# A change to a kernel

A Trainium2 kernel in raw Bass. Each change is traced through the code before it is run; then its result is given, and at the end why.

## The inputs

From the reference program:

~~~python
D_MODEL = 1024
BATCH = 1
SEQ = 512
DEPTH = 2
CHUNK = 64
D_MIX = D_MODEL
A_WIDTH = D_MIX // 4
A_HEADS = 4
A_HEAD_DIM = A_WIDTH // A_HEADS
A_BLOCK = 128
POOL_WINDOWS = (2, 4, 8, 16)
B_WIDTH = D_MIX // 4
B_GROUP_DIM = B_WIDTH // len(POOL_WINDOWS)
C_WIDTH = D_MIX - A_WIDTH - B_WIDTH
C_HEADS = 8
C_HEAD_DIM = C_WIDTH // C_HEADS
ROPE_BASE = 10000.0
IN_COLS = 2 * A_WIDTH + B_WIDTH + 4 * C_WIDTH
D_FF = ((8 * D_MODEL // 3 + 127) // 128) * 128
CONV_WIDTH = 3
EPS = 1e-6
DEPTH_2 = 1
D_RNN = D_MODEL // 2
RNN_BLOCKS = 8
RNN_BLOCK = D_RNN // RNN_BLOCKS
CONV_WIDTH_2 = 4
LRU_C = 8.0
N_HEADS = 8
HEAD_DIM = 64
N_KV = 2
REP = N_HEADS // N_KV
D_ATT = N_HEADS * HEAD_DIM
CMP_LEN = 32
CMP_STRIDE = 16
CMP_HIDDEN = 256
SLC_BLOCK = 64
SLC_TOPK = 16
WINDOW = 512
Q_BLOCK = 64
D_FF_2 = 4 * D_MODEL
NEG = -1e30
FORCED = 1e4
_drawn_inputs = setup_inputs
def setup_inputs(seed=0):
    out = dict(first_inputs(seed))
    for name, value in second_inputs(seed + 1).items():
        if name != "x":
            out[name + "_2"] = value
    return out
def setup_inputs(seed=0):
    import zlib
    import numpy as np
    out = dict(_drawn_inputs(seed))
    spreads = {}
    factors = {'a_vnorm_g': 5.748, 'lru_ba_2': 56.751, 'lru_bx_2': 25.725, 'cmp_pos_k_2': 8.0}
    for name, (base, spread) in spreads.items():
        noise = np.random.default_rng([zlib.crc32(name.encode()), seed]).standard_normal(out[name].shape)
        drawn = base * np.exp(spread * noise) if base else spread * noise
        out[name] = __import__('jax').numpy.asarray(drawn.astype(out[name].dtype))
    for name, factor in factors.items():
        out[name] = (out[name] * factor).astype(out[name].dtype)
    return out
~~~

## The kernel

This version passes the check below. Parts that the changes do not touch are left out, as marked.

~~~python
import numpy as np
import concourse.bass as bass
from concourse import mybir
from contextlib import ExitStack
F32 = mybir.dt.float32
F32R = mybir.dt.float32r
ALU = mybir.AluOpType
ACT = mybir.ActivationFunctionType
AX = mybir.AxisListType
P = 128
S = 512
D = 1024
KT = D // P
LAYERS = 2
NT = S // P
DFF = 2816
GRP = 2 * P
NG = DFF // GRP
DFF2 = 4096
NG2 = DFF2 // GRP
HD = 64
# ... lines 22 to 25 left out
RING = 3
ADA_SLABS = 24
W_IN, W_OUT = 11, 4
MLP0 = W_IN + W_OUT
LAYER_SLABS = MLP0 + 3 * NG
# ... lines 31 to 38 left out
PC_CONV, PC_CONVN = 48, 16 * NG
PC_FINAL = PC_CONV + LAYERS * PC_CONVN
# ... lines 41 to 46 left out
PC_RCONV = PC_POSTMLP + 8
# ... lines 48 to 74 left out
def constants():
# ... lines 76 to 91 left out
    half = HD // 2
# ... lines 93 to 102 left out
    for first in range(2):
# ... lines 104 to 118 left out
def build(nc, weights, ada, params, xin, wsT, bsb_in, bw_in, cst1, cst2, gatew, w2k, w2v_in, lruw, yout):
    ctx = ExitStack()
    with ctx:
# ... lines 122 to 126 left out
        def keep(name, shape, dt=F32):
            t = at(name, shape, dt, top[0])
            top[0] += -(-size(shape) // 32) * 32
            return t
        def sem(name):
            return ctx.enter_context(nc.semaphore(name))
# ... lines 133 to 143 left out
        eps = keep("eps", [P, 1])
        std = keep("std", [P, S])
# ... lines 146 to 151 stand in the diff
        ident = keep1[:, 0:P]
        ones = keep1[:, P:2 * P]
# ... lines 154 to 167 left out
        va = keep("va", [P, NT, GRP])
        sqb = at("sqb", [P, 2, S], F32, va_at)
        y = at("y", [P, 4, S], F32, va_at)
        st_at = top[0]
        xb = keep("xb", [P, NT, GRP])
# ... lines 173 to 190 left out
        adab = at("adab", [P, 8, GRP], F32, va_at + 8192)
# ... lines 192 to 216 left out
        sqb2 = at("sqb2", [P, 2, S], F32, kcv_at)
        nt2 = at("nt2", [P, 2, S], F32, kcv_at + 4096)
# ... lines 219 to 236 left out
        ymix = at("ymix", [P, KT, S], F32, big)
# ... lines 238 to 243 left out
        ps = ctx.enter_context(nc.psum_tensor("ps", [P, 8, S], F32))
        def bank(b):
            return ps[:, b, :]
# ... lines 247 to 257 left out
        lru_exp = sem("lru_exp")
        lru_step = sem("lru_step")
# ... lines 260 to 265 stand in the diff
        ws_masked = sem("ws_masked")
        fm_evac, tm_evac = sem("fm_evac"), sem("tm_evac")
# ... lines 268 to 273 left out
        mix_hi, mix_split = sem("mix_hi"), sem("mix_split")
# ... lines 275 to 280 left out
        half_done, mix_added = sem("half_done"), sem("mix_added")
# ... lines 282 to 285 left out
        ada_loaded, ada_done, ada_evac = sem("ada_loaded"), sem("ada_done"), sem("ada_evac")
        ada_term, ada_summed = sem("ada_term"), sem("ada_summed")
        xf_ready = sem("xf_ready")
# ... lines 289 to 306 left out
        sq4_ready, sq4_used, std4_ready, rstd4_ready = sem("sq4_ready"), sem("sq4_used"), sem("std4_ready"), sem("rstd4_ready")
        nt4_ready, nh4_ready, nl4_ready = sem("nt4_ready"), sem("nh4_ready"), sem("nl4_ready")
# ... lines 309 to 320 left out
        def col(i, n=1):
            return prm[:, i:i + n] if isinstance(i, int) else prm[:, bass.ds(i, n)]
# ... lines 323 to 377 left out
        def _(pe):
# ... lines 379 to 385 left out
            def slab_fm(n, s, b0, fresh=None, half=None, kts=tuple(range(KT)), start=True, stop=True):
                pe.wait_ge(slab_split, n + 1)
                order = [(m, i) for m in range(2) for i in range(len(kts))]
                if fresh is not None:
                    order.sort(key=lambda o: o[1])
                for m, i in order:
                    if fresh is not None and m == 0:
                        pe.wait_ge(fresh[0], fresh[1] + i + 1)
                    kt = kts[i]
                    w = slice(kt * GRP + m * P, kt * GRP + m * P + P)
                    last = product(bank(b0 + m), wh[:, s, w], wl[:, s, w], xh[:, kt, :], xl[:, kt, :],
                                   start and i == 0, stop and i == len(kts) - 1)
                    if half is not None and m == 0 and i == len(kts) - 1:
                        last.then_inc(half, 1)
                if stop:
                    last.then_inc(slab_used, 1)
            def slab_tm(n, s, b0):
                pe.wait_ge(slab_split, n + 1)
                for i in range(NT):
                    out = ps[:, b0 + i // 2, (i % 2) * GRP:(i % 2 + 1) * GRP]
                    tok = slice(i * P, (i + 1) * P)
                    for kt in range(KT):
# ... lines 408 to 417 stand in the diff
                pe.wait_ge(sq_ready, nk * KT + KT)
                pe.matmul(bank(7), ones, buf[:, 1, :], start=False, stop=True).then_inc(sum_done, 1)
            def ada_part(a):
                past(pe, ada_summed, a + 1)
                past(pe, ada_evac, a)
                for m in range(2):
                    last = pe.matmul(ps[:, 7, m:m + 1], ada_acc[:, m * P:(m + 1) * P], ones[:, 0:1], start=True, stop=True)
# ... lines 425 to 427 left out
            with pe.Fori(0, LAYERS) as l:
                n0 = l * LAYER_SLABS
# ... lines 430 to 434 left out
                for c in range(W_IN):
                    if c >= 2:
                        evacuated(c - 2)
                    if c in fm_slabs:
                        slab_fm(n0 + c, c % RING, 2 * (c % 2), fresh=(nl_ready, l * 2 * KT) if c == 0 else None)
# ... lines 440 to 444 left out
                    if c == 1:
                        pe.wait_ge(rstd_ready, l * 2 + 1)
# ... lines 447 to 449 left out
                    if c in (5, 7):
                        src, o = (q, 0) if c == 5 else (k, 4)
# ... lines 452 to 454 left out
                        for i in range(4):
                            if o:
                                pe.wait_ge(rope_part, l * 8 + i + 1)
                            pe.matmul(bank(4 + i), rot, src[:, i, :], start=True, stop=True).then_inc(rot_ready, 1)
# ... lines 459 to 480 left out
                with pe.Fori(0, 2) as it:
# ... lines 482 to 499 left out
                    pe.wait_ge(mix_split, l * 8 + 4)
# ... lines 501 to 517 left out
                others, turned = (0, 1, 2, 3), tuple(4 + i for i in turn_order)
                bank0 = [2 * ((W_IN + w) % 2) for w in range(W_OUT)]
                pe.wait_ge(mix_split, l * 8 + 4)
                slab_fm(n0 + W_IN, W_IN % RING, bank0[0], kts=others, stop=False)
                for t in range(2):
                    pe.wait_ge(gsq_ready, l * 4 + t + 3)
# ... lines 524 to 531 stand in the diff
                def up(j, n, s, fresh=None):
                    past(pe, up_scaled, l * 4 * NG + j * 4)
                    slab_fm(n, s, 0, fresh)
                    if fresh is not None:
                        sum_added(l * 2 + 1, l * 2 + 1, sqb)
                    slab_fm(n + 1, (s + 1) % RING, 2)
                def down(j, par, n, s):
# ... lines 539 to 541 left out
                    for o in range(KT):
                        if o >= 3:
                            past(pe, ffn_added, l * 8 * NG + j * 8 + o - 2)
                        for kt in range(2):
                            w = slice(kt * D + o * P, kt * D + o * P + P)
                            last = product(bank(4 + o % 3), wh[:, s, w], wl[:, s, w], ah[:, par, kt, :], al[:, par, kt, :],
                                           kt == 0, kt == 1)
                        last.then_inc(down_done if o < KT - 1 else slab_used, 1)
                up(0, n0 + MLP0, MLP0 % RING, fresh=(nl_ready, l * 2 * KT + KT))
                ada_part(l * NG)
                with pe.Fori(0, (NG - 1) // 2) as it:
                    for v in range(2):
                        j = it * 2 + (1 + v)
                        n = n0 + it * 6 + (MLP0 + 2 + 3 * v)
                        up(j, n, (MLP0 + 2) % RING)
                        down(it * 2 + v, v, n + 2, (MLP0 + 4) % RING)
# ... lines 558 to 565 stand in the diff
                n = B2 + c
                if evacs[c]:
# ... lines 568 to 572 left out
                else:
                    slab_fm(n, n % RING, 2 * (c % 2), fresh=(nl_ready, 4 * KT) if c == 0 else None)
# ... lines 575 to 602 left out
            for kv in range(2):
                for part in range(2):
# ... lines 605 to 616 left out
                    if kv == 0 and part == 0:
                        pe.wait_ge(proj2_evac, 7)
                        for i in range(4):
                            pe.wait_ge(sq4_ready, i + 1)
                            pe.matmul(bank(0), ones, rr[:, i, :], start=(i == 0), stop=(i == 3)).then_inc(sq4_used, 1)
# ... lines 622 to 635 left out
            pe.wait_ge(std4_ready, 1)
# ... lines 637 to 696 left out
            pe.wait_ge(nl4_ready, 4)
            slab_fm(WO2, WO2 % RING, 0, kts=(0, 1), stop=False)
# ... lines 699 to 714 stand in the diff
            def down2(g, par, n, s):
                past(pe, act2_split, g * 2 + 2)
                pe.wait_ge(slab_split, n + 1)
                past(pe, y2_added, g * 8)
                for o in range(KT):
                    if o >= 4:
                        past(pe, y2_added, g * 8 + o - 3)
                    for kt in range(2):
                        w = slice(kt * D + o * P, kt * D + o * P + P)
# ... lines 724 to 726 left out
            up2(0, FF0, FF0 % RING, fresh=(nl_ready, 5 * KT))
            with pe.Fori(0, (NG2 - 1) // 3) as it:
                for v in range(3):
                    n = it * 6 + (FF0 + 1 + 2 * v)
# ... lines 731 to 737 stand in the diff
                act.sem_inc(s, 1)
            act.dma_start(prm[:, :], params).then_inc(params_loaded, 16)
# ... lines 740 to 747 left out
            def square(nk, i, buf, src, alone=None, th=None):
                if i >= 2 and alone is not None:
                    act.wait_ge(sq_used, alone * KT + i - 1)
# ... lines 751 to 762 stand in the diff
                    act.activation(xh[:, i, :], buf[:, i % 2, :], ACT.Identity, bias=mod[:, shift + i:shift + i + 1])\
                       .then_inc(nh_ready, 1)
            def high_x(i, gain):
                act.activation(xh[:, i, :], x[:, i, :], ACT.Copy, scale=gain).then_inc(nh_ready, 1)
            act.wait_ge(params_loaded, 16)
            act.activation(silu_c[:, :], col(PC_C, KT), ACT.Silu).then_inc(silu_c_ready, 1)
            act.wait_ge(lru_step, 1)
            act.activation(lru_c[:, 1, :], lru_c[:, 0, :], ACT.Exp, scale=-1.0).then_inc(lru_exp, 1)
            act.wait_ge(eps_set, 1)
            high(0, 0, 0)
            for i in range(KT):
                if i % (KT // 2) == 0:
                    act.wait_ge(x_loaded[i // (KT // 2)], 16)
                square(0, i, sqb, x, th=0)
            for dst, src in ((t1[:, :], cst1[:, C1_KEEP:C1_N]), (bsb[:, :, :], bsb_in), (bw[:, :, :], bw_in)):
                act.dma_start(dst, src).then_inc(tables_loaded, 16)
            with act.Fori(0, LAYERS) as l:
                n0 = l * LAYER_SLABS
                n3 = l * (LAYER_SLABS // RING)
                for i in range(KT):
                    high_x(i, col(l * PC_LN + (PC_L + i)))
                high(n0 + 2, 2, n3)
                root(th=l * 2)
                for c in range(W_IN):
# ... lines 787 to 793 left out
                    if c == 1:
                        act.wait_ge(rt_done, l + 1)
                        act.activation(rtok[:, :], ps[:, 7, 0:NT], ACT.Copy).then_inc(rt_ready, 1)
                        act.wait_ge(rt_ready, l + 1)
                    if c in (1, 2, 7, 8):
                        for i in range(NT):
                            src = ps[:, b0 + i // 2, (i % 2) * GRP:(i % 2 + 1) * GRP]
# ... lines 801 to 807 left out
                    if c == 1:
# ... lines 809 to 813 left out
                        act.activation(vss[:, 1, :], vss[:, 0, :], ACT.Sqrt, bias=eps[:, :], scale=1.0 / GRP).then_inc(vstd_ready, 1)
# ... lines 815 to 824 left out
                for j in range(2):
                    act.wait_ge(yb_ready, l * 2 + j + 1)
                    act.activation(xh[:, 2 + j, :], bank(4 + j), ACT.Copy, scale=col(l * PC_LN + (PC_L + 10 + j))).then_inc(mix_hi, 1)
# ... lines 828 to 841 left out
                for t in range(2):
                    act.wait_ge(gr_ready, l * 4 + t + 1)
                    act.activation(ya[:, t, :], ya[:, t, :], ACT.Sqrt).then_inc(gsd_ready, 1)
# ... lines 845 to 847 left out
                for turn, i in enumerate(turn_order):
                    if turn == 2:
                        for t in range(2):
                            act.wait_ge(gr_ready, l * 4 + t + 3)
                            act.activation(gsq[:, t, :], gsq[:, t, :], ACT.Sqrt).then_inc(gsd_ready, 1)
# ... lines 853 to 873 left out
                def conv_tap(r, j):
                    c = l * PC_CONVN + j * 16 + (PC_CONV + r * 4)
                    past(act, up_scaled, l * 4 * NG + j * 4 + r + 1)
                    act.activation(cv[:, r, :], upb[:, r, :], ACT.Identity, bias=col(c + 3), scale=col(c + 2)).then_inc(cv_init, 1)
# ... lines 878 to 892 left out
                mlp_step(0, n0, n3, MLP0, 0)
                with act.Fori(0, (NG - 1) // 2) as it:
                    for v in range(2):
                        j = it * 2 + (1 + v)
                        base, thirds, c = n0 + it * 6, n3 + it * 2, MLP0 + 2 + 3 * v
# ... lines 898 to 900 left out
                        ahead(c + 2, base, thirds)
# ... lines 902 to 908 stand in the diff
            for t in range(ADA_SLABS - LAYERS * NG):
                act.dma_start(adab_tail[:, t, :, :].rearrange("p k c -> p (k c)"), ada[LAYERS * NG + t, :, :]).then_inc(ada_loaded, 16)
# ... lines 911 to 917 stand in the diff
            high(B2 + 2, (B2 + 2) % RING, (B2 + 2) // RING)
# ... lines 919 to 921 left out
            for c in range(CMP0 - B2):
# ... lines 923 to 925 left out
                for m in range(2):
# ... lines 927 to 932 left out
                    elif c in (3, 4):
                        i = 2 * (c - 3) + m
                        act.activation(cx[:, i, :], bank(b0 + m), ACT.Identity, bias=col(PC_RCONV + 5 * i + 4),
                                       scale=col(PC_RCONV + 5 * i + 3)).then_inc(cx_init, 1)
                    elif c in (5, 6):
                        last = act.activation(gg[:, 2 * (c - 5) + m, :], bank(b0 + m), ACT.Gelu_apprx_tanh)
                    else:
                        last = act.activation(q2[:, 2 * (c - 7) + m, :], bank(b0 + m), ACT.Copy, scale=-HD ** -0.5)
                if c not in (3, 4):
                    last.then_inc(proj2_evac, 1)
                if c == 2:
                    act.wait_ge(zeroed, 1)
                    for kv in range(2):
                        for g in range(2):
# ... lines 947 to 949 left out
                            act.activation(kkh[:, kv, g, S:S + 31:2], col(PC_POS + 16 * kv, 16), ACT.Copy).then_inc(kkh_ready, 1)
# ... lines 951 to 955 left out
                if c == 6:
                    act.wait_ge(sig_ready, 8)
                    act.wait_ge(lru_step, 15)
                    for i in range(4):
                        act.activation(mm[:, i, :], rr[:, i, :], ACT.Tanh, scale=lru_c[:, 5, i:i + 1]).then_inc(th_ready, 1)
                    act.wait_ge(th_ready, 4)
                    for i in range(4):
                        act.activation(rr[:, i, :], rr[:, i, :], ACT.Exp, scale=lru_c[:, 4, i:i + 1]).then_inc(decay_ready, 1)
                    for i in range(4):
                        act.activation(mm[:, i, :], mm[:, i, :], ACT.Sqrt, scale=-1.0).then_inc(sqrt_ready, 1)
                after(n)
            act.wait_ge(gate_ready, 1)
            act.activation(gates[:, :, :].rearrange("p i c -> p (i c)"), ps[:, 4, 0:NT * 24], ACT.Sigmoid).then_inc(gates_sig, 1)
# ... lines 969 to 971 left out
            act.wait_ge(sq4_used, 4)
            act.activation(std[:, :], bank(0), ACT.Sqrt, bias=eps[:, :], scale=2.0 / D).then_inc(std4_ready, 1)
            for kv in range(2):
                for part in range(2):
                    if part == 0 and kv == 1:
                        for i in range(4):
                            act.wait_ge(nt4_ready, i + 1)
# ... lines 979 to 986 left out
                for m in range(2):
                    for g in range(2):
                        act.activation(hid[:, kv, m, g, 0:N_CMP], ps[:, 2 + 4 * kv + m, g * CMPC:g * CMPC + N_CMP],
                                       ACT.Gelu_apprx_tanh, bias=hbias[:, 2 * kv + m:2 * kv + m + 1]).then_inc(hid_ready, 1)
# ... lines 991 to 995 left out
            def attend(r, first):
                def stage(g):
                    h = slice(HD * g, HD * g + HD)
                    act.activation(qc[h, g, :], cols(q2_f[h, :], r * S, S), ACT.Copy)
                    act.activation(tsl[:, g, :], alibi, ACT.Copy, scale=cols(slopes, r + 4 * g, 1)).then_inc(staged2, 1)
                def exps(U):
# ... lines 1002 to 1006 left out
                    else:
                        act.activation(pb[:, U % 3, 0:P], pb[:, U % 3, 0:P], ACT.Exp, scale=-1.0).then_inc(exp_done, 1)
# ... lines 1009 to 1022 left out
                for U in range(18):
# ... lines 1024 to 1026 left out
                    if U == 3 and first:
# ... lines 1028 to 1030 left out
                    if U == 5 and not first:
# ... lines 1032 to 1045 left out
            for i in range(4):
                if i >= 2:
# ... lines 1048 to 1055 stand in the diff
            for w in range(4):
                n = WO2 + w
                used(n)
                for m in range(2):
                    act.activation(ymix[:, 2 * w + m, :], bank(2 * (w % 2) + m), ACT.Copy).then_inc(y_ready, 1)
                for m in range(2):
                    act.wait_ge(y_ready, 2 * w + m + 1)
# ... lines 1063 to 1073 stand in the diff
                used(n)
                past(act, ab_ready, g * 2)
# ... lines 1076 to 1081 left out
                if n_s is not None:
# ... lines 1083 to 1094 left out
                used(n + 1)
                after(n + 1)
# ... lines 1097 to 1103 stand in the diff
                dve.sem_inc(s, 1)
            dve.memset(eps[:, :], EPS).then_inc(eps_set, 1)
            dve.wait_ge(params_loaded, 16)
            dve.wait_ge(silu_c_ready, 1)
            lam = col(PC_LAM, 4)
# ... lines 1109 to 1116 left out
            lru_op(dve.reciprocal(lru_c[:, 2, :], lru_c[:, 2, :]))
# ... lines 1118 to 1126 left out
            def add_square(nk, th, i, buf):
                dve.wait_ge(sq_ready, nk * KT + i + 1)
                if i == 1:
                    ins = dve.tensor_tensor(std[:, :], buf[:, 0, :], buf[:, 1, :], ALU.add)
                else:
                    dve.wait_ge(sq_added, th * (KT - 2) + i - 1)
                    ins = dve.tensor_tensor(std[:, :], std[:, :], buf[:, i % 2, :], ALU.add)
                ins.then_inc(sq_added, 1)
            def inverse(nk):
# ... lines 1136 to 1148 stand in the diff
                                             xh[:, i, :].bitcast(F32), ALU.add, ALU.subtract).then_inc(nl_ready, 1)
# ... lines 1150 to 1156 stand in the diff
            def ada_sum(a, buf, loaded):
                dve.wait_ge(ada_loaded, loaded * 16)
                past(dve, ada_done, a)
                for kt in range(KT):
                    if kt == 0:
                        ins = dve.tensor_scalar(ada_acc[:, :], buf[:, 0, :], silu_c[:, 0:1], None, ALU.mult)
                    else:
                        dve.wait_ge(ada_term, a * (KT - 1) + kt)
                        ins = dve.scalar_tensor_tensor(ada_acc[:, :], buf[:, kt, :], silu_c[:, kt:kt + 1], ada_acc[:, :],
                                                       ALU.mult, ALU.add)
                    ins.then_inc(ada_term if kt < KT - 1 else ada_summed, 1)
            def ada_out(a):
                past(dve, ada_done, a + 1)
                dve.tensor_tensor(cols(mod, a * 2, 2), ps[:, 7, 0:2], col(a * 2 + PC_ADAB, 2), ALU.add).then_inc(ada_evac, 1)
            for i in range(1, KT - 1):
                add_square(0, 0, i, sqb)
            dve.wait_ge(ws_loaded, 16)
            dve.memset(ws[HD:P, :, 0:HD], 0.0).then_inc(ws_masked, 1)
            with dve.Fori(0, LAYERS) as l:
                n0 = l * LAYER_SLABS
                low_x(l * 2, lambda i: col(l * PC_LN + (PC_L + i)))
                inverse(l * 2)
                def evacuate(c, dst, i0):
                    dve.wait_ge(slab_used, n0 + (c + 1 + RING))
# ... lines 1181 to 1195 left out
                dve.reciprocal(vss[:, 2, :], vss[:, 1, :]).then_inc(vr_ready, 1)
# ... lines 1197 to 1220 left out
                for j in range(2):
                    dve.wait_ge(mix_hi, l * 8 + j + 1)
                    dve.tensor_tensor(xl[:, j, :], ya[:, j, :], xh[:, j, :].bitcast(F32), ALU.subtract).then_inc(mix_split, 1)
                for j in range(2):
                    dve.wait_ge(mix_hi, l * 8 + j + 3)
                    dve.scalar_tensor_tensor(xl[:, 2 + j, :], bank(4 + j), col(l * PC_LN + (PC_L + 10 + j)),
                                             xh[:, 2 + j, :].bitcast(F32), ALU.mult, ALU.subtract).then_inc(mix_split, 1)
                with dve.Fori(0, 2) as it:
# ... lines 1229 to 1248 left out
                    dve.reciprocal(dev_tmp[:, :], dev_tmp[:, :]).then_inc(gi_ready, 1)
# ... lines 1250 to 1254 left out
                for half in range(2):
                    turns = [(2 * half + t, turn_order[2 * half + t], (gsq if half else ya)[:, t, :]) for t in range(2)]
                    for turn, i, dev in turns[:2 * half]:
# ... lines 1258 to 1260 left out
                        dve.reciprocal(dev, dev).then_inc(gr_ready, 1)
                    for turn, i, dev in turns:
                        dve.wait_ge(gsd_ready, l * 4 + turn + 1)
                        dve.scalar_tensor_tensor(y[:, i, :], y[:, i, :], col(l * PC_LN + (PC_L + 12 + i)), dev, ALU.mult,
# ... lines 1265 to 1269 left out
                    for turn, i, dev in turns:
                        dve.wait_ge(mix_hi, l * 8 + turn + 5)
                        dve.tensor_tensor(xl[:, 4 + i, :], y[:, i, :], xh[:, 4 + i, :].bitcast(F32), ALU.subtract).then_inc(mix_split, 1)
                for i in range(KT):
                    w = i // 2
                    if i == KT - 1:
                        add_square(l * 2 + 1, l * 2 + 1, i - 1, sqb)
                    if i % 2 == 0:
                        dve.wait_ge(half_done, l * W_OUT + w + 1)
                    else:
                        dve.wait_ge(slab_used, l * LAYER_SLABS + (W_IN + w + 1 + RING))
                    dve.tensor_tensor(x[:, i, :], x[:, i, :], bank(2 * ((W_IN + w) % 2) + i % 2), ALU.add).then_inc(mix_added, 1)
# ... lines 1282 to 1287 stand in the diff
                        dve.wait_ge(slab_used, n + (r // 2 + 1 + RING))
                    dve.tensor_tensor(upb[:, r, :], bank(r), rstd[:, :], ALU.mult).then_inc(up_scaled, 1)
                def conv_middle(j, r):
                    c0 = l * PC_CONVN + j * 16 + PC_CONV
                    dve.wait_ge(cv_init, l * 4 * NG + j * 4 + r + 1)
                    dve.scalar_tensor_tensor(cv[:, r, 1:S], upb[:, r, 0:S - 1], col(c0 + (r * 4 + 1)), cv[:, r, 1:S],
                                             ALU.mult, ALU.add).then_inc(conv_mid, 1)
                def conv_first(j, r):
                    c0 = l * PC_CONVN + j * 16 + PC_CONV
                    dve.wait_ge(conv_mid, l * 4 * NG + j * 4 + r + 1)
                    dve.scalar_tensor_tensor(cv[:, r, 2:S], upb[:, r, 0:S - 2], col(c0 + r * 4), cv[:, r, 2:S],
# ... lines 1299 to 1317 left out
                        between(o)
                for r in range(2):
# ... lines 1320 to 1326 stand in the diff
                each(conv_first, 0, (2, 3))
                each(gate, 0, (0, 1))
# ... lines 1329 to 1331 left out
                with dve.Fori(0, (NG - 1) // 2) as it:
                    for v in range(2):
                        j = it * 2 + (1 + v)
                        n = n0 + it * 6 + (MLP0 + 2 + 3 * v)
# ... lines 1336 to 1348 left out
                        ada_sum(l * NG + j, adab, l * NG + j + 1)
# ... lines 1350 to 1352 left out
                        ada_out(l * NG + j)
                def next_norm(o):
# ... lines 1355 to 1370 stand in the diff
                ada_sum(LAYERS * NG + t, adab_tail[:, t, :, :], ADA_SLABS)
# ... lines 1372 to 1379 left out
            for kv in range(2):
                for g in range(2):
# ... lines 1382 to 1385 left out
                    dve.tensor_tensor(kkl[:, kv, g, S:S + 31:2], col(PC_POS + 16 * kv, 16), kkh[:, kv, g, S:S + 31:2].bitcast(F32),
                                      ALU.subtract).then_inc(kk_split, 1)
            for c in range(2):
                for tap in (1, 2, 3):
                    for m in range(2):
# ... lines 1391 to 1395 left out
                        dve.scalar_tensor_tensor(cx[:, i, tap:S], ps[:, 2 * ((c + 1) % 2) + m, 0:S - tap],
                                                 col(PC_RCONV + 5 * i + 3 - tap), cx[:, i, tap:S],
# ... lines 1398 to 1416 left out
                dve.tensor_tensor(cx[:, i, :], cx[:, i, :], gg[:, i, :], ALU.mult).then_inc(rnn_ready, 1)
# ... lines 1418 to 1433 stand in the diff
            dve.wait_ge(rnn_ready, 4)
            branch_norm(0, cx, PC_NRNN, lambda i: mm[:, i, :])
            dve.wait_ge(gates_ready, 1)
            def attend(r, first):
                def minima(U):
                    g, v = U // 9, U % 9
                    past(dve, s2_done, r * 18 + U + 1)
                    past(dve, t_done, r * 18 + U - 2 if U >= 3 or not first else 0)
                    if v < 8:
# ... lines 1443 to 1445 left out
                        dve.tensor_tensor_reduce(out=pb[:, U % 3, 0:w], in0=ps[:, U % 3, 0:w], in1=tsl[:, g, S - w:S], scale=1.0,
# ... lines 1447 to 1461 left out
                def weigh(U):
                    g, v = U // 9, U % 9
                    dve.wait_ge(exp_done, r * 18 + U + 1)
                    if v < 8:
                        i = v % 4
                        w = (i + 1) * P
                        dve.reciprocal(soft[:, 2, U:U + 1], soft[:, 1, U:U + 1]).then_inc(rs_ready, 1)
# ... lines 1469 to 1471 left out
                    else:
# ... lines 1473 to 1476 left out
                        dve.reciprocal(cst[:, 2, :], cst[:, 1, :]).then_inc(cmp_step, 1)
# ... lines 1478 to 1481 left out
                        dve.tensor_tensor(c31, c31, cst[:, 3, :].rearrange("p (i a) -> p i a", a=1).broadcast_to((P, NT, N_CMP)),
# ... lines 1483 to 1493 left out
            attend(0, True)
# ... lines 1495 to 1505 stand in the diff
                        dve.tensor_tensor(x[:, i - 1, :], x[:, i - 1, :], ymix[:, i - 1, :], ALU.add).then_inc(x2_ready, 1)
# ... lines 1507 to 1514 stand in the diff
            def relu_square(g, r):
# ... lines 1516 to 1522 left out
            def add_down2(g, n, between):
                for o in range(KT):
# ... lines 1525 to 1528 left out
                    dve.tensor_tensor(ymix[:, o, :], ymix[:, o, :], bank(2 + o % 4), ALU.add).then_inc(y2_added, 1)
# ... lines 1530 to 1536 left out
                    def activation(o):
                        if o in (1, 2):
                            relu_square(it * 3 + (1 + v), o - 1)
                        if o in (3, 4):
                            relu_low(it * 3 + (1 + v), (1 + v) % 3, o - 3)
                    add_down2(it * 3 + v, it * 6 + (FF0 + 2 + 2 * v), activation)
            def last_norm(o):
# ... lines 1544 to 1550 stand in the diff
    return w.reshape(2, P, D).transpose(1, 0, 2).reshape(P, SLABW)
def columns(v):
    return v.reshape(-1, P).T
def kernel(**inputs):
# ... lines 1555 to 1565 left out
    for l in range(LAYERS):
        for c in range(W_IN):
# ... lines 1568 to 1651 left out
~~~

## The check

Each version is built for the chip and then run in the instruction-level simulator with its race detector on. The run must end, and the outputs must be finite and agree with the reference within bounds. A version can fail by a data race, a semaphore race, a deadlock, NaN or inf, wrong values, a read of memory that it has not written, or a refusal by the build. The simulator fills memory that was never written with NaN and refuses most reads of bytes that still belong to an earlier tile.

## Change 1, to the kernel above

~~~diff
--- before.py
+++ after.py
@@ -146,6 +146,7 @@
         rstd = keep("rstd", [P, S])
         rtok = keep("rtok", [P, NT])
         gains = keep("gains", [P, 4, KT])
+        inv_tok = keep("inv_tok", [P, 2, NT])
         lru_c = keep("lru_c", [P, 6, 4])
         ada_acc = keep("ada_acc", [P, GRP])
         arena = top[0]
@@ -260,6 +261,7 @@
         sq_ready, sq_used = sem("sq_ready"), sem("sq_used")
         sq_added, sum_done = sem("sq_added"), sem("sum_done")
         std_ready, rstd_ready = sem("std_ready"), sem("rstd_ready")
+        diag_ready, spread_done = sem("diag_ready"), sem("spread_done")
         nt_ready, nh_ready, nl_ready = sem("nt_ready"), sem("nh_ready"), sem("nl_ready")
         bw_ready = sem("bw_ready")
         kpad_zero = sem("kpad_zero")
@@ -408,10 +410,22 @@
                         w = slice(kt * GRP, (kt + 1) * GRP)
                         last = product(out, xh[:, kt, tok], xl[:, kt, tok], wh[:, s, w], wl[:, s, w], kt == 0, kt == KT - 1)
                 last.then_inc(slab_used, 1)
-            def sum_squares(nk, th, buf):
+            def token_sums(squares, start, stop):
+                for t in range(NT):
+                    last = pe.matmul(ps[:, 7, t:t + 1], squares[:, t * P:(t + 1) * P], ones[:, 0:1], start=start, stop=stop)
+                return last
+            def sum_squares(nk, buf):
                 for i in range(KT):
                     pe.wait_ge(sq_ready, nk * KT + i + 1)
-                    pe.matmul(bank(7), ones, buf[:, i % 2, :], start=(i == 0), stop=(i == KT - 1)).then_inc(sq_used, 1)
+                    token_sums(buf[:, i % 2, :], i == 0, i == KT - 1).then_inc(sq_used, 1)
+            def sum_added_tokens(nk, th, buf):
+                pe.wait_ge(sq_added, th * (KT - 2) + (KT - 2))
+                token_sums(std, True, False)
+                pe.wait_ge(sq_ready, nk * KT + KT)
+                token_sums(buf[:, 1, :], False, True).then_inc(sum_done, 1)
+            def spread(k):
+                pe.wait_ge(diag_ready, k + 1)
+                pe.matmul(bank(6), ones, rstd[:, :], start=True, stop=True).then_inc(spread_done, 1)
             def sum_added(nk, th, buf):
                 pe.wait_ge(sq_added, th * (KT - 2) + (KT - 2))
                 pe.matmul(bank(7), ones, std[:, :], start=True, stop=False)
@@ -524,8 +538,11 @@
                     pe.matmul(bank(6 + t), head_mean, gsq[:, t, :], start=True, stop=True).then_inc(var_ready, 1)
                 slab_fm(n0 + W_IN + 1, (W_IN + 1) % RING, bank0[1], kts=others, stop=False)
                 for w in range(2):
-                    slab_fm(n0 + W_IN + w, (W_IN + w) % RING, bank0[w], fresh=(mix_split, l * 8 + 4), half=half_done, kts=turned,
-                            start=False)
+                    slab_fm(n0 + W_IN + w, (W_IN + w) % RING, bank0[w], fresh=(mix_split, l * 8 + 4), kts=turned[:2], start=False,
+                            stop=False)
+                for w in range(2):
+                    slab_fm(n0 + W_IN + w, (W_IN + w) % RING, bank0[w], fresh=(mix_split, l * 8 + 6), half=half_done,
+                            kts=turned[2:], start=False)
                 for w in range(2, W_OUT):
                     pe.wait_ge(mix_added, l * KT + 2 * (w - 1))
                     slab_fm(n0 + W_IN + w, (W_IN + w) % RING, bank0[w], half=half_done)
@@ -558,8 +575,10 @@
                         ada_part(l * NG + j)
                 down(NG - 1, 0, n0 + (LAYER_SLABS - 1), (LAYER_SLABS - 1) % RING)
             past(pe, ada_evac, LAYERS * NG)
-            sum_added(4, 4, sqb)
-            sum_squares(5, 0, sqb2)
+            sum_added_tokens(4, 4, sqb)
+            spread(0)
+            sum_squares(5, sqb2)
+            spread(1)
             pe.wait_ge(tables2_loaded, 16 * 5)
             evacs = (None, None, 1, 2, 3, None, None, 4, 5)
             for c in range(CMP0 - B2):
@@ -699,16 +718,19 @@
             past(pe, att_evac, 8)
             for i in range(4):
                 pe.wait_ge(sq4_ready, 4 + i + 1)
-                pe.matmul(bank(7), ones, sqb2[:, i % 2, :], start=(i == 0), stop=(i == 3)).then_inc(sq4_used, 1)
+                token_sums(sqb2[:, i % 2, :], i == 0, i == 3).then_inc(sq4_used, 1)
             slab_fm(WO2, WO2 % RING, 0, kts=(2, 3), start=False, stop=False)
+            spread(2)
             slab_fm(WO2 + 1, (WO2 + 1) % RING, 2, kts=(0, 1, 2, 3), stop=False)
             for w in range(2):
                 slab_fm(WO2 + w, (WO2 + w) % RING, 2 * w, fresh=(nl4_ready, 4), kts=(4, 5, 6, 7), start=False)
             for w in range(2, 4):
                 pe.wait_ge(y_ready, 2 * (w - 1))
                 slab_fm(WO2 + w, (WO2 + w) % RING, 2 * (w % 2))
-            sum_added(6, 5, sqb2)
-            sum_squares(7, 1, sqb2)
+            sum_added_tokens(6, 5, sqb2)
+            spread(3)
+            sum_squares(7, sqb2)
+            spread(4)
             def up2(g, n, s, fresh=None):
                 past(pe, rl_ready, g * 2)
                 slab_fm(n, s, 0, fresh)
@@ -731,7 +753,8 @@
                     up2(it * 3 + (1 + v), n, (FF0 + 1 + 2 * v) % RING)
                     down2(it * 3 + v, v, n + 1, (FF0 + 2 + 2 * v) % RING)
             down2(NG2 - 1, (NG2 - 1) % 3, SLABS - 1, (SLABS - 1) % RING)
-            sum_added(8, 6, sqb2)
+            sum_added_tokens(8, 6, sqb2)
+            spread(5)
         @block.scalar
         def _(act):
             for s in scalar_counts:
@@ -751,12 +774,11 @@
                 elif i >= 2:
                     act.wait_ge(sq_added, th * (KT - 2) + max(1, i - 2))
                 act.activation(buf[:, i % 2, :], src[:, i, :], ACT.Square).then_inc(sq_ready, 1)
-            def root(alone=None, th=None):
-                if alone is not None:
-                    act.wait_ge(sq_used, alone * KT + KT)
-                else:
-                    act.wait_ge(sum_done, th + 1)
+            def root(th):
+                act.wait_ge(sum_done, th + 1)
                 act.activation(std[:, :], bank(7), ACT.Sqrt, bias=eps[:, :], scale=1.0 / D).then_inc(std_ready, 1)
+            def root_tokens(over=D):
+                return act.activation(inv_tok[:, 0, :], ps[:, 7, 0:NT], ACT.Sqrt, bias=eps[:, :], scale=1.0 / over)
             def highs(sk, buf, shift):
                 for i in range(KT):
                     act.wait_ge(nt_ready, (sk - 2 * LAYERS) * KT + i + 1)
@@ -902,7 +924,8 @@
                 for i in range(KT):
                     past(act, ffn_added, l * 8 * NG + (8 * NG - 8 + i + 1))
                     square(l * 2 + 2, i, sqb, x, th=l * 2 + 2)
-            root(th=4)
+            act.wait_ge(sum_done, 5)
+            root_tokens().then_inc(std_ready, 1)
             for dst, src in ((t2[:, :], cst2), (gw[:, :, :], gatew), (w2kp[:, :, :, :], w2k), (w2v[:, :, :], w2v_in),
                              (lru[:, :, :, :], lruw)):
                 act.dma_start(dst, src).then_inc(tables2_loaded, 16)
@@ -911,7 +934,9 @@
             for i in range(KT):
                 act.wait_ge(xf_ready, i + 1)
                 square(5, i, sqb2, x, alone=0)
-            root(alone=0)
+            act.wait_ge(sq_used, KT)
+            act.wait_ge(rstd_ready, 5)
+            root_tokens().then_inc(std_ready, 1)
             act.wait_ge(tables2_loaded, 16 * 5)
             act.activation(gwh[:, :, :], gw[:, :, :], ACT.Copy).then_inc(gwh_ready, 1)
             highs(4, nt2, shift=0)
@@ -1048,8 +1073,7 @@
                     act.wait_ge(sq4_used, 4 + i - 1)
                 act.activation(sqb2[:, i % 2, :], att[:, i, :], ACT.Square).then_inc(sq4_ready, 1)
             act.wait_ge(sq4_used, 8)
-            act.wait_ge(rstd4_ready, 1)
-            act.activation(std[:, :], bank(7), ACT.Sqrt, bias=eps[:, :], scale=2.0 / D).then_inc(std4_ready, 1)
+            root_tokens(D // 2).then_inc(std4_ready, 1)
             for i in range(4):
                 act.wait_ge(nt4_ready, 4 + i + 1)
                 act.activation(xh[:, 4 + i, :], nt2[:, i % 2, :], ACT.Copy).then_inc(nh4_ready, 1)
@@ -1063,11 +1087,13 @@
                     square(6, 2 * w + m, sqb2, ymix, th=5)
                 if w < 3:
                     after(n)
-            root(th=5)
+            act.wait_ge(sum_done, 6)
+            root_tokens().then_inc(std_ready, 1)
             for i in range(KT):
                 act.wait_ge(x2_ready, i + 1)
                 square(7, i, sqb2, x, alone=1)
-            root(alone=1)
+            act.wait_ge(sq_used, 2 * KT)
+            root_tokens().then_inc(std_ready, 1)
             highs(5, nt2, shift=24)
             after(FF0 - 1)
             def relu_step(g, n, thirds, n_s, par):
@@ -1097,7 +1123,8 @@
             for i in range(KT):
                 past(act, y2_added, 8 * NG2 - 8 + i + 1)
                 square(8, i, sqb2, ymix, th=6)
-            root(th=6)
+            act.wait_ge(sum_done, 7)
+            root_tokens().then_inc(std_ready, 1)
         @block.vector
         def _(dve):
             for s in vector_counts:
@@ -1136,13 +1163,22 @@
                 dve.wait_ge(std_ready, nk + 1)
                 dve.reciprocal(rstd[:, :], std[:, :]).then_inc(rstd_ready, 1)
                 dve.wait_ge(rstd_ready, nk + 1)
+            def inverse_tokens(root_ready, n, made, n_made, k):
+                dve.wait_ge(root_ready, n)
+                dve.reciprocal(inv_tok[:, 1, :], inv_tok[:, 0, :]).then_inc(made, 1)
+                dve.wait_ge(made, n_made)
+                dve.tensor_tensor(rstd[:, :].rearrange("p (i t) -> p i t", i=NT),
+                                  ident.rearrange("p (a t) -> p a t", a=1).broadcast_to((P, NT, P)),
+                                  inv_tok[:, 1, :].rearrange("p (i a) -> p i a", a=1).broadcast_to((P, NT, P)),
+                                  ALU.mult).then_inc(diag_ready, 1)
+                dve.wait_ge(spread_done, k + 1)
             def low_x(sk, gain):
                 for i in range(KT):
                     dve.wait_ge(nh_ready, sk * KT + i + 1)
                     dve.scalar_tensor_tensor(xl[:, i, :], x[:, i, :], gain(i), xh[:, i, :].bitcast(F32), ALU.mult, ALU.subtract)\
                        .then_inc(nl_ready, 1)
-            def normalise(nk, sk, buf, gain, shift):
-                inverse(nk)
+            def normalise(nk, sk, buf, gain, shift, k):
+                inverse_tokens(std_ready, nk + 1, rstd_ready, nk + 1, k)
                 def low(i):
                     dve.wait_ge(nh_ready, sk * KT + i + 1)
                     dve.scalar_tensor_tensor(xl[:, i, :], buf[:, i % 2, :], mod[:, shift + i:shift + i + 1],
@@ -1150,7 +1186,7 @@
                 for i in range(KT):
                     if i >= 2:
                         dve.wait_ge(nl_ready, sk * KT + i - 1)
-                    dve.scalar_tensor_tensor(buf[:, i % 2, :], x[:, i, :], gain(i), rstd[:, :], ALU.mult, ALU.mult).then_inc(nt_ready, 1)
+                    dve.scalar_tensor_tensor(buf[:, i % 2, :], x[:, i, :], gain(i), bank(6), ALU.mult, ALU.mult).then_inc(nt_ready, 1)
                     if i >= 1:
                         low(i - 1)
                 low(KT - 1)
@@ -1282,6 +1318,7 @@
                     if 2 <= i < KT - 1:
                         add_square(l * 2 + 1, l * 2 + 1, i - 1, sqb)
                 low_x(l * 2 + 1, lambda i: col(l * PC_LN + (PC_L + 16 + i)))
+                ada_sum(l * NG, adab, l * NG + 1)
                 inverse(l * 2 + 1)
                 def scale_up(j, n, r):
                     if r % 2 == 0:
@@ -1320,7 +1357,6 @@
                     scale_up(0, n0 + MLP0, r)
                 each(conv_middle, 0, (0, 1))
                 each(conv_first, 0, (0, 1))
-                ada_sum(l * NG, adab, l * NG + 1)
                 for r in range(2, 4):
                     scale_up(0, n0 + MLP0, r)
                 each(conv_middle, 0, (2, 3))
@@ -1355,16 +1391,16 @@
                     if o >= 2:
                         add_square(l * 2 + 2, l * 2 + 2, o - 1, sqb)
                 add_down(NG - 1, n0 + (LAYER_SLABS - 1), next_norm)
-            inverse(4)
+            inverse_tokens(std_ready, 5, rstd_ready, 5, 0)
             for i in range(KT):
-                dve.scalar_tensor_tensor(x[:, i, :], x[:, i, :], col(PC_FINAL + i), rstd[:, :], ALU.mult, ALU.mult).then_inc(xf_ready, 1)
+                dve.scalar_tensor_tensor(x[:, i, :], x[:, i, :], col(PC_FINAL + i), bank(6), ALU.mult, ALU.mult).then_inc(xf_ready, 1)
             past(dve, ada_evac, LAYERS * NG)
             def fold(n, scale, g):
                 dve.scalar_tensor_tensor(gains[:, n, :], mod[:, scale:scale + KT], 1.0, col(g, KT), ALU.add, ALU.mult).then_inc(gains_ready, 1)
             for n, (scale, g) in enumerate(((8, PC_PREMIX), (16, PC_POSTMIX), (32, PC_PREMLP))):
                 fold(n, scale, g)
             dve.wait_ge(gains_ready, 3)
-            normalise(5, 4, nt2, lambda i: gains[:, 0, i:i + 1], shift=0)
+            normalise(5, 4, nt2, lambda i: gains[:, 0, i:i + 1], shift=0, k=1)
             dve.wait_ge(gwh_ready, 1)
             dve.tensor_tensor(gwl[:, :, :], gw[:, :, :], gwh[:, :, :].bitcast(F32), ALU.subtract).then_inc(gw_split, 1)
             for t in range(ADA_SLABS - LAYERS * NG):
@@ -1418,16 +1454,20 @@
             dve.wait_ge(gates_sig, 1)
             dve.tensor_scalar(gates[:, 0, 0:8], gates[:, 0, 0:8], seen, None, ALU.mult).then_inc(gates_ready, 1)
             def branch_norm(b, src, g, buf):
-                dve.wait_ge(std4_ready, b + 1)
-                dve.reciprocal(rstd[:, :], std[:, :]).then_inc(rstd4_ready, 1)
-                dve.wait_ge(rstd4_ready, b + 1)
+                if b == 0:
+                    dve.wait_ge(std4_ready, 1)
+                    dve.reciprocal(rstd[:, :], std[:, :]).then_inc(rstd4_ready, 1)
+                    dve.wait_ge(rstd4_ready, 1)
+                else:
+                    inverse_tokens(std4_ready, 2, rstd4_ready, 2, 2)
+                by = rstd[:, :] if b == 0 else bank(6)
                 def low4(i):
                     dve.wait_ge(nh4_ready, 4 * b + i + 1)
                     dve.tensor_tensor(xl[:, 4 * b + i, :], buf(i), xh[:, 4 * b + i, :].bitcast(F32), ALU.subtract).then_inc(nl4_ready, 1)
                 for i in range(4):
                     if 4 * b + i >= 2:
                         dve.wait_ge(nl4_ready, 4 * b + i - 1)
-                    dve.scalar_tensor_tensor(buf(i), src[:, i, :], col(g + i), rstd[:, :], ALU.mult, ALU.mult).then_inc(nt4_ready, 1)
+                    dve.scalar_tensor_tensor(buf(i), src[:, i, :], col(g + i), by, ALU.mult, ALU.mult).then_inc(nt4_ready, 1)
                     if i >= 1:
                         low4(i - 1)
                 low4(3)
@@ -1495,11 +1535,11 @@
             with dve.Fori(1, 4) as r:
                 attend(r, False)
             branch_norm(1, att, PC_NATT, lambda i: nt2[:, i % 2, :])
-            def post_norm(nk, n, first):
-                inverse(nk)
+            def post_norm(nk, n, first, k):
+                inverse_tokens(std_ready, nk + 1, rstd_ready, nk + 1, k)
                 for i in range(KT + 1):
                     if i < KT:
-                        dve.scalar_tensor_tensor(ymix[:, i, :], ymix[:, i, :], gains[:, n, i:i + 1], rstd[:, :], ALU.mult, ALU.mult)\
+                        dve.scalar_tensor_tensor(ymix[:, i, :], ymix[:, i, :], gains[:, n, i:i + 1], bank(6), ALU.mult, ALU.mult)\
                            .then_inc(pn_ready, 1)
                     if i >= 1:
                         dve.wait_ge(pn_ready, first + i)
@@ -1507,8 +1547,8 @@
             for i in range(1, KT - 1):
                 add_square(6, 5, i, sqb2)
             dve.wait_ge(gains_ready, 4)
-            post_norm(6, 1, 0)
-            normalise(7, 5, nt2, lambda i: gains[:, 2, i:i + 1], shift=24)
+            post_norm(6, 1, 0, 3)
+            normalise(7, 5, nt2, lambda i: gains[:, 2, i:i + 1], shift=24, k=4)
             dve.wait_ge(x2_ready, KT)
             dve.memset(ymix[:, :, :], 0.0).then_inc(y_zero, 1)
             dve.wait_ge(y_zero, 1)
@@ -1544,7 +1584,7 @@
                 if o >= 2:
                     add_square(8, 6, o - 1, sqb2)
             add_down2(NG2 - 1, SLABS - 1, last_norm)
-            post_norm(8, 3, KT)
+            post_norm(8, 3, KT, 5)
 def slab8(w):
     return w.reshape(KT, P, GRP).transpose(1, 0, 2).reshape(P, SLABW)
 def slab2(w):
~~~

### Trace

1. Hunks in order.
- New tile `inv_tok` [128,2,4], and new semaphores `diag_ready`, `spread_done`.
- PE: `token_sums` writes columns `ps[:, 7, t:t+1]` for t = 0..3. `sum_squares` now calls it, `sum_added_tokens` is new, and `spread` writes bank 6 from `rstd`.
- PE, layer mix: the `turned` part is split in two passes over w = 0, 1.
- PE, six norms: k = 0..5 use token sums in bank 7 and a spread into bank 6.
- ACT: `root` loses its `alone` form. `root_tokens` writes `inv_tok[:, 0, :]` from `ps[:, 7, 0:4]`. A `rstd_ready` 5 wait comes in and a `rstd4_ready` wait goes out.
- DVE: `inverse_tokens` is new. Norms read `bank(6)` instead of `rstd`. `ada_sum(l * NG, ...)` moves ahead of `inverse(l * 2 + 1)`.

2. Split of `turned`. After the two `others` passes (`stop=False`), w = 0 takes turned[:2], waiting for `mix_split` l*8+5 and l*8+6. Then w = 1 takes the same pair. The second loop waits for l*8+7 and l*8+8, with `start=False` and `stop` at i == 1. Each (w, m) bank receives kts others, turned[:2], turned[2:], which is eight terms. `slab_used` is incremented only where `stop` is true, so once per slab in order w = 0, 1. `half_done` fires on m == 0, i == 1 of the final part. The last `mix_split` values depend on `var_ready` work issued earlier on PE. All counts match.

3. Move of `ada_sum`. It waits `ada_loaded` ≥ (l*NG+1)*16 and `past(dve, ada_done, a)`. It produces `ada_summed`, which PE wants only in `ada_part(l * NG)`, after `up(0, ...)`. Could the load be issued by ACT only after an `up_scaled` wait, which now comes later on DVE? The place of that `dma_start` is in left-out ACT lines (853 to 873 or 878 to 892). The printed lines do not decide it. A stall there stays possible but unshown.
`adab` starts at va_at + 8192, and `y` is 4*512*4 = 8192 bytes from va_at, so those two do not overlap.

4. Operand shapes of `token_sums`. The stationary operand is `squares[:, t*128:(t+1)*128]`, [128,128]. The moving operand is `ones[:, 0:1]`, [128,1]. The output is [128,1], whose partition p is the sum for token t*128+p. `ada_part` already multiplies by `ones[:, 0:1]` into bank 7. The orientation is right.

5. Accumulation flags. Do four open groups in bank 7 survive one another? Take `sum_added_tokens(4, 4, sqb)`.
- Call one is `token_sums(std, True, False)`. At t = 0, `start=True` clears the bank's bits, writes column 0 and sets its bit.
- At t = 1, `start=True` again clears the bits of the whole 2 KiB bank on all four quadrants, column 0 included, then sets column 1. t = 2 and t = 3 do the same.
- After the call the data of all four columns is present, but only column 3 has its bit set.
- Call two is `token_sums(buf[:, 1, :], False, True)`. At t = 0 the bit is clear, so column 0 is overwritten by the sums of square 7 alone. t = 1 and t = 2 likewise. At t = 3 the bit is set and it accumulates.
The Trainium skill's PSUM page says that a `first_mm` matmul clears the bits over the whole bank, and that a later matmul without it overwrites where the bit is clear. This is the case it warns about, with no error raised.

6. Effect in numbers. `std` here holds squares 0 to 6, seven of the eight channel tiles. Tokens 0 to 383 lose it and keep one tile of eight. The mean square comes out near 1/8 and the inverse root about 2.8 times too large. Tokens 384 to 511 are right. Values stay positive, so Sqrt and reciprocal are finite.

7. `sum_squares(5, sqb2)`. At i = 0, four starts leave only column 3 with its bit. At i = 1, columns 0 to 2 are overwritten and get their bits. i = 2..7 then accumulate. Those columns hold seven of eight terms, an error near 7% in the mean square. The branch norm (four terms) keeps three of four. k = 3 and k = 5 repeat the large loss. Does anything cancel it? `post_norm(8, 3, KT, 5)` scales `ymix` by bank 6 and feeds the last residual, with no norm shown after it. So nothing does.

8. Spread arithmetic. `rstd` viewed [P,4,128] becomes ident[p,t] * inv[p,i], a diagonal block per i. `ones` transposed times it gives inv of token i*128+t on all partitions, in one 512-column bank. It is written wholly by a `start=True` matmul. This half is right.

9. Orders around bank 6. `down` uses banks 4 + o%3, so 6 included, and DVE's final adds precede `diag_ready` 1. Spread(1) needs `diag_ready` 2, which follows `std_ready`, `sq_used` 8 and `xf_ready` 8, after the last read of bank 6 by the final-gain ops. `down2` uses banks 2 to 5. In these norms DVE is the sole reader of bank 6 while PE fills 0 to 3 or bank 7.

10. `inv_tok` and `rstd` reuse. Slot 0 for k = 1 is guarded by `act.wait_ge(rstd_ready, 5)`. Later slot 0 writes follow `sum_done`, `sq_used` or `sq4_used` counts reached through DVE's earlier norm. Slot 1 and `rstd` are rewritten by DVE after `dve.wait_ge(spread_done, k + 1)`. DVE waits on `made` between reciprocal and diagonal. `bank(6)` is the single PSUM input of each scaling op, beside SBUF `x`, `att` or `ymix`. No race appears.

11. Counts. `sum_done` has 4 from the layers, then 5, 6, 7, as ACT waits. `sq_used` is incremented once per tile on the last of four matmuls, so 8 and 16 match.

12. Weighing. By the PSUM page, the bit clearing in bank 7 happens on every schedule and corrupts three of four token blocks, finite and large. The unseen `ada_loaded` issue point could only give an earlier stall. The forecast is wrong values.

Verdict before the run: it gives wrong values (chance of passing: 4 in 100).

### Result

The version failed with a data race.

~~~text
PsumBankConflict: PSUM bank conflict (core 0): PE WRITE(ps) and the earlier Activation READ(ps) both use PSUM bank 7, partitions 0-31, and nothing orders them: the earlier instruction is Activation instruction #126 and engine PE is only synchronized with Activation instructions through #124.
Prior Instruction I-4849 : ACT Activation wait:S[sum_done]>=R[Activation_tmp_4575] out=[dt.float32@std_60_set:[[512, 128], [1, 512]]] in=[dt.float32@ps_set+3584:[[4096, 128], [1, 512]], dt.float32@eps_59_set:[[1, 128], [1, 1]], 0.0009765625, 0] func=ActivationFunctionType.Sqrt  update:S[std_ready]++1
Current Instruction I-1698 :  PE Matmult wait:S[ada_evac]>=R[PE_tmp_336] out=[dt.float32@ps_set+3584:[[4096, 128], [1, 1]]] in=[dt.float32@keep1_56_set+128:[[256, 128], [1, 1]], dt.float32@ada_acc_66_set:[[256, 128], [1, 128]]] start_tensor_calc=True stop_tensor_calc=True tile_size=(128, 128) tile_position=(0, 0) 
~~~

## Trying a fix

PE's write I-1698 is `ada_part`'s matmul into bank 7. Activation's earlier read, I-4849 (#126), is `root`'s Sqrt after `sum_done`; PE is synchronized only through #124. In `up(0, ...)`, `sum_added` fills bank 7, then `ada_part(l * NG)` waits only for `ada_summed` and `ada_evac`. Formerly `ada_sum(l * NG, ...)` followed `inverse(l * 2 + 1)`, whose `std_ready` wait ordered the read first. Moving it ahead removed that path. PE needs `std_ready` at `l * 2 + 2` before `ada_part`; waiting there keeps the move. Step 5 names a separate fault in `token_sums`: each start clears its predecessors' bits. Only t = 0 should start; the other columns, their bits cleared, overwrite. That one line serves every call.

~~~diff
--- before.py
+++ after.py
@@ -413,5 +413,5 @@
             def token_sums(squares, start, stop):
                 for t in range(NT):
-                    last = pe.matmul(ps[:, 7, t:t + 1], squares[:, t * P:(t + 1) * P], ones[:, 0:1], start=start, stop=stop)
+                    last = pe.matmul(ps[:, 7, t:t + 1], squares[:, t * P:(t + 1) * P], ones[:, 0:1], start=start and t == 0, stop=stop)
                 return last
             def sum_squares(nk, buf):
@@ -566,4 +566,5 @@
                         last.then_inc(down_done if o < KT - 1 else slab_used, 1)
                 up(0, n0 + MLP0, MLP0 % RING, fresh=(nl_ready, l * 2 * KT + KT))
+                pe.wait_ge(std_ready, l * 2 + 2)
                 ada_part(l * NG)
                 with pe.Fori(0, (NG - 1) // 2) as it:
~~~

The two `root` calls per layer make `std_ready` reach `l * 2 + 2` exactly at the conflicting read. Its `sum_done` comes from PE before the new wait, so no cycle forms, and the next increment needs a later PE sum. With one start per bank, all four columns keep every term. The later `spread` and `inv_tok` orders have not yet run and could hide another fault, as could left-out lines; the printed waits make a pass likely. Chance of passing: 84 in 100.

The patched version stopped with an error in the simulator.

~~~text
RuntimeError: I-2206: start=False matmul into ps outside an open accumulation group in that PSUM bank (none started, already stopped, or the data belongs to another group): missing start=True?
~~~

### A second try, on top of the first

The bank 7 race is not reported again; the first try's `token_sums` line fell short. I-2206, numbered after `ada_part`'s I-1698, is likely one of its matmuls: the message names a `start=False` write into `ps` outside an open group. After the patch only column 0 was started, so columns 1 to 3 never belonged to its group; in the closing call, t = 0 also passed `stop=True` before t = 1 to 3 wrote. One group must therefore own all four columns from its first matmul to its last. A moving operand of four columns, ones in column t and zeros elsewhere, lets every matmul write `ps[:, 7, 0:NT]`: the first starts, the last stops, and the others add zero to foreign columns. Sliding over seven stored columns supplies every selector, for `sum_squares`, `sum_added_tokens` and the branch norm alike.

~~~diff
--- before.py
+++ after.py
@@ -148,4 +148,5 @@
         gains = keep("gains", [P, 4, KT])
         inv_tok = keep("inv_tok", [P, 2, NT])
+        token_pick = keep("token_pick", [P, 2 * NT - 1])
         lru_c = keep("lru_c", [P, 6, 4])
         ada_acc = keep("ada_acc", [P, GRP])
@@ -413,5 +414,6 @@
             def token_sums(squares, start, stop):
                 for t in range(NT):
-                    last = pe.matmul(ps[:, 7, t:t + 1], squares[:, t * P:(t + 1) * P], ones[:, 0:1], start=start and t == 0, stop=stop)
+                    last = pe.matmul(ps[:, 7, 0:NT], squares[:, t * P:(t + 1) * P], token_pick[:, NT - 1 - t:2 * NT - 1 - t],
+                                     start=start and t == 0, stop=stop and t == NT - 1)
                 return last
             def sum_squares(nk, buf):
@@ -1131,4 +1133,7 @@
             for s in vector_counts:
                 dve.sem_inc(s, 1)
+            dve.memset(token_pick[:, 0:NT - 1], 0.0)
+            dve.memset(token_pick[:, NT - 1:NT], 1.0)
+            dve.memset(token_pick[:, NT:2 * NT - 1], 0.0)
             dve.memset(eps[:, :], EPS).then_inc(eps_set, 1)
             dve.wait_ge(params_loaded, 16)
~~~

Every matmul of a sum now has the same output, one start and one stop, so the group stays open and every column keeps all its terms. The three memsets are disjoint and precede DVE increments that PE waits for, such as `sq_added`. The new tile takes 28 bytes per partition, which `keep` rounds up to 32, whose room rests on left-out lines. Later orders around bank 6 and `inv_tok` remain unrun, but the printed waits cover them, so a pass is likely. Chance of passing: 83 in 100.

The patched version passed the check.

The pass confirms both mends together, not singly; the patch cures the race, giving up only the overlap that raced; it was not run on a chip. The second `root` call of a layer stands in left-out lines; its count rests on the printed `inverse(l * 2 + 1)`, which waits for the same `l * 2 + 2`. In the second try, "columns 1 to 3 never belonged to its group" is not borne out: the message speaks of a group "in that PSUM bank" and does not say which of its three cases held. The early stop at t = 0, which the try also names, is one of them. So "One group must therefore own all four columns" is not shown: stopping only at the last t, without `token_pick`, may suffice.

## Why change 1 failed

The rule for the race is in the message and on the Trainium skill's PSUM page: a PE write and a ScalarE read of one bank and quadrant at once raise `PSUM_COLLISION`, and the reader can get wrong data. Before the change, `ada_summed` carried DVE's `dve.wait_ge(std_ready, nk + 1)` to PE. A chip is exposed if the two overlap; the slab into banks 2 and 3 between them may often hide it (not run).

The refused matmul met a rule of the simulator: for matmuls called as in this kernel, one without a start needs a group still open in its bank. In the closing call of `sum_added_tokens`, the first try's `stop=stop` ended the group at t = 0, before three more columns were added. By the PSUM page, `last_mm` has no observable effect on trn2, so this early stop alone would not change the sums there; the repeated starts of change 1 would. By that page the second try therefore answers the simulator's rule, while the `std_ready` wait and the single start mend what a chip would meet.

The trace in hindsight. Step 3 stood on the moved line and asked only whether `ada_loaded` could stall and whether `adab` overlaps `y`. It named `ada_summed` as what `ada_part(l * NG)` wants, but never asked what that semaphore had implied for bank 7. The printed `root`, `inverse`, `ada_part` and the `up(0, ...)` call show the lost order.

Steps 9 and 10 checked bank 6, `inv_tok` and `rstd`, and step 10's "No race appears" left this bank 7 pair untested. Step 12 ranked only the flags and a stall, though this race sits in the layer loop, before the first token sum.

Step 5's flag fault is real by the PSUM page, but the run of change 1 stopped earlier (its effect alone: not run). The step followed `start` and not `stop`, which the first try left true at every t of a closing call. The patched version starts and stops each sum once. Step 7 misstates a number: seven of eight equal terms is 12.5% low in mean square, about 7% high in the inverse root.

To carry over. When a producer is moved ahead of a wait on its own engine, list every consumer of its semaphore and check which earlier reads and writes, those of PSUM banks included, that wait had been ordering for them.
